# Filler matmuls on the tensor engine through the indexed-attention phase of a raw Bass two-layer step kernel

A Trainium2 kernel in raw Bass, reviewed for correctness before it was run.

## The reference

~~~python
import math
import jax, jax.numpy as jnp
from jax import lax
import numpy as np
D_MODEL = 1024
BATCH = 1
SEQ = 512
DEPTH = 2
DEC_BATCH = 1
DEC_SEQ = 32
PAST_LEN = 256
CHUNK = 64
HEAD_DIM = 64
N_HEADS_A = 8
N_HEADS_B = 8
WIDTH_A = N_HEADS_A * HEAD_DIM
WIDTH_B = N_HEADS_B * HEAD_DIM
MIX_WIDTH = WIDTH_A + WIDTH_B
IDX_HEADS = 8
IDX_DIM = 64
TOPK_MAX = 256
Q_BLOCK = 128
N_BUCKETS = 32
T5_MAX_DISTANCE = 128
D_FF = 2816
CONV_WIDTH = 3
EPS = 1e-6
PROJ_SPLITS = (WIDTH_A, WIDTH_A, WIDTH_A, WIDTH_B, WIDTH_B, WIDTH_B, IDX_HEADS * IDX_DIM, IDX_DIM, IDX_HEADS)
PROJ_WIDTH = 3 * WIDTH_A + 3 * WIDTH_B + IDX_HEADS * IDX_DIM + IDX_DIM + IDX_HEADS
kernel_name = "hybrid_stickbreaking_dsa_convffn_step"
def rms_norm(x, g):
    xf = x.astype(jnp.float32)
    y = xf * lax.rsqrt(jnp.mean(xf * xf, axis=-1, keepdims=True) + EPS)
    return (y * g.astype(jnp.float32)).astype(x.dtype)
def split_cols(a, sizes):
    out, start = [], 0
    for s in sizes:
        out.append(a[..., start:start + s])
        start += s
    return out
def to_blocks(a, bs):
    B, T = a.shape[:2]
    return a.reshape((B, T // bs, bs) + a.shape[2:]).swapaxes(0, 1)
def from_blocks(a):
    a = a.swapaxes(0, 1)
    return a.reshape((a.shape[0], a.shape[1] * a.shape[2]) + a.shape[3:])
def t5_bucket(rel):
    half = N_BUCKETS // 2
    max_exact = half // 2
    base = jnp.where(rel > 0, half, 0)
    n = jnp.abs(rel)
    large = max_exact + (jnp.log(jnp.maximum(n, 1).astype(jnp.float32) / max_exact)
                         / math.log(T5_MAX_DISTANCE / max_exact) * (half - max_exact)).astype(jnp.int32)
    large = jnp.minimum(large, half - 1)
    return base + jnp.where(n < max_exact, n, large)
def stick_breaking(q, k, v, q_pos, k_pos):
    B, T, H, dh = q.shape
    bs = min(Q_BLOCK, T)
    scale = dh ** -0.5
    def block(args):
        qb, pb = args
        z = jnp.einsum('bqhd,bkhd->bhqk', qb, k).astype(jnp.float32) * scale
        causal = (k_pos[None, :] < pb[:, None])[None, None]
        log_beta = jax.nn.log_sigmoid(z)
        log_1mb = jnp.where(causal, jax.nn.log_sigmoid(-z), 0.0)
        between = lax.cumsum(log_1mb, axis=3, reverse=True) - log_1mb
        w = jnp.where(causal, jnp.exp(log_beta + between), 0.0)
        return jnp.einsum('bhqk,bkhd->bqhd', w.astype(v.dtype), v)
    out = lax.map(block, (to_blocks(q, bs), q_pos.reshape(T // bs, bs)))
    return from_blocks(out)
def indexed_sparse_attention(q, k, v, qi, ki, wi, q_pos, k_pos, rel_bias, top_k):
    B, T, H, dh = q.shape
    L = k.shape[1]
    bs = min(Q_BLOCK, T)
    kf = k.reshape(B, L, H * dh)
    vf = v.reshape(B, L, H * dh)
    gather = jax.vmap(lambda a, i: a[i])
    def block(args):
        qb, qib, wib, pb = args
        s = jax.nn.relu(jnp.einsum('bqhd,bkd->bqhk', qib, ki).astype(jnp.float32) * IDX_DIM ** -0.5)
        score = jnp.einsum('bqhk,bqh->bqk', s, wib.astype(jnp.float32) * IDX_HEADS ** -0.5)
        admissible = (k_pos[None, :] // CHUNK) <= (pb[:, None] // CHUNK)
        score = jnp.where(admissible[None], score, -jnp.inf)
        _, idx = lax.top_k(score, top_k)
        sel_pos = k_pos[idx]
        valid = (sel_pos // CHUNK) <= (pb[None, :, None] // CHUNK)
        ks = gather(kf, idx).reshape(B, bs, top_k, H, dh)
        vs = gather(vf, idx).reshape(B, bs, top_k, H, dh)
        logits = jnp.einsum('bqhd,bqkhd->bqhk', qb, ks).astype(jnp.float32) * dh ** -0.5
        bias = rel_bias[t5_bucket(sel_pos - pb[None, :, None])].astype(jnp.float32)
        logits = logits + jnp.swapaxes(bias, 2, 3)
        logits = jnp.where(valid[:, :, None, :], logits, -jnp.inf)
        p = jax.nn.softmax(logits, axis=-1)
        return jnp.einsum('bqhk,bqkhd->bqhd', p.astype(vs.dtype), vs)
    out = lax.map(block, (to_blocks(q, bs), to_blocks(qi, bs), to_blocks(wi, bs), q_pos.reshape(T // bs, bs)))
    return from_blocks(out)
def conv_ffn(h, conv_state, w_up, conv_w, conv_b, w_down):
    T = h.shape[1]
    u = h @ w_up
    ext = jnp.concatenate([conv_state, u], axis=1)
    c = conv_b
    for i in range(CONV_WIDTH):
        c = c + ext[:, i:i + T] * conv_w[i]
    a, g = jnp.split(c, 2, axis=-1)
    y = (jax.nn.silu(g) * a) @ w_down
    return y, ext[:, ext.shape[1] - (CONV_WIDTH - 1):]
def trunk_layer(x, q_pos, caches, top_k, rel_bias, norm1, w_in, q_norm, k_norm, w_out, norm2, w_up, conv_w, conv_b, w_down):
    B, T, _ = x.shape
    h = rms_norm(x, norm1)
    a_q, a_k, a_v, b_q, b_k, b_v, i_q, i_k, i_w = split_cols(h @ w_in, PROJ_SPLITS)
    a_q = a_q.reshape(B, T, N_HEADS_A, HEAD_DIM)
    a_k = a_k.reshape(B, T, N_HEADS_A, HEAD_DIM)
    a_v = a_v.reshape(B, T, N_HEADS_A, HEAD_DIM)
    b_q = rms_norm(b_q.reshape(B, T, N_HEADS_B, HEAD_DIM), q_norm)
    b_k = rms_norm(b_k.reshape(B, T, N_HEADS_B, HEAD_DIM), k_norm)
    b_v = b_v.reshape(B, T, N_HEADS_B, HEAD_DIM)
    i_q = i_q.reshape(B, T, IDX_HEADS, IDX_DIM)
    new_rows = (a_k, a_v, b_k, b_v, i_k)
    if caches is None:
        ka, va, kb, vb, ki = new_rows
        conv_state = jnp.zeros((B, CONV_WIDTH - 1, 2 * D_FF), x.dtype)
    else:
        ka, va, kb, vb, ki = [jnp.concatenate([c, r], axis=1) for c, r in zip(caches[:5], new_rows)]
        conv_state = caches[5]
    k_pos = jnp.arange(ka.shape[1], dtype=jnp.int32)
    o_a = stick_breaking(a_q, ka, va, q_pos, k_pos)
    o_b = indexed_sparse_attention(b_q, kb, vb, i_q, ki, i_w, q_pos, k_pos, rel_bias, top_k)
    x = x + jnp.concatenate([o_a.reshape(B, T, WIDTH_A), o_b.reshape(B, T, WIDTH_B)], axis=-1) @ w_out
    f, conv_new = conv_ffn(rms_norm(x, norm2), conv_state, w_up, conv_w, conv_b, w_down)
    return x + f, new_rows + (conv_new,)
def setup_inputs(seed: int = 0) -> dict:
    key = jax.random.key(seed)
    ks = jax.random.split(key, 20)
    f32 = jnp.float32
    nrm = lambda k, shape, s=1.0: jax.random.normal(k, shape, f32) * s
    return {
        "x_prompt": nrm(ks[0], (BATCH, SEQ, D_MODEL)),
        "x_sample": nrm(ks[1], (DEC_BATCH, DEC_SEQ, D_MODEL)),
        "cache_a_k": nrm(ks[2], (DEPTH, DEC_BATCH, PAST_LEN, N_HEADS_A, HEAD_DIM)),
        "cache_a_v": nrm(ks[3], (DEPTH, DEC_BATCH, PAST_LEN, N_HEADS_A, HEAD_DIM)),
        "cache_b_k": nrm(ks[4], (DEPTH, DEC_BATCH, PAST_LEN, N_HEADS_B, HEAD_DIM)),
        "cache_b_v": nrm(ks[5], (DEPTH, DEC_BATCH, PAST_LEN, N_HEADS_B, HEAD_DIM)),
        "cache_idx_k": nrm(ks[6], (DEPTH, DEC_BATCH, PAST_LEN, IDX_DIM)),
        "state_ffn_conv": nrm(ks[7], (DEPTH, DEC_BATCH, CONV_WIDTH - 1, 2 * D_FF)),
        "rel_bias": nrm(ks[8], (N_BUCKETS, N_HEADS_B), 0.5),
        "norm1": 1.0 + nrm(ks[9], (DEPTH, D_MODEL), 0.01),
        "w_in": nrm(ks[10], (DEPTH, D_MODEL, PROJ_WIDTH), D_MODEL ** -0.5),
        "q_norm": 1.0 + nrm(ks[11], (DEPTH, HEAD_DIM), 0.01),
        "k_norm": 1.0 + nrm(ks[12], (DEPTH, HEAD_DIM), 0.01),
        "w_out": nrm(ks[13], (DEPTH, MIX_WIDTH, D_MODEL), MIX_WIDTH ** -0.5),
        "norm2": 1.0 + nrm(ks[14], (DEPTH, D_MODEL), 0.01),
        "w_up": nrm(ks[15], (DEPTH, D_MODEL, 2 * D_FF), D_MODEL ** -0.5),
        "conv_w": nrm(ks[16], (DEPTH, CONV_WIDTH, 2 * D_FF), CONV_WIDTH ** -0.5),
        "conv_b": nrm(ks[17], (DEPTH, 2 * D_FF), 0.01),
        "w_down": nrm(ks[18], (DEPTH, D_FF, D_MODEL), D_FF ** -0.5),
    }
def reference(x_prompt, x_sample, cache_a_k, cache_a_v, cache_b_k, cache_b_v, cache_idx_k, state_ffn_conv,
              rel_bias, norm1, w_in, q_norm, k_norm, w_out, norm2, w_up, conv_w, conv_b, w_down):
    t_p = x_prompt.shape[1]
    t_s = x_sample.shape[1]
    past = cache_a_k.shape[2]
    pos_p = jnp.arange(t_p, dtype=jnp.int32)
    pos_s = past + jnp.arange(t_s, dtype=jnp.int32)
    topk_p = min(TOPK_MAX, t_p // 4)
    topk_s = min(TOPK_MAX, (past + t_s) // 4)
    yp, ys = x_prompt, x_sample
    p_states, s_states = [], []
    for l in range(DEPTH):
        lw = (rel_bias, norm1[l], w_in[l], q_norm[l], k_norm[l], w_out[l], norm2[l], w_up[l], conv_w[l], conv_b[l], w_down[l])
        yp, st_p = trunk_layer(yp, pos_p, None, topk_p, *lw)
        caches = (cache_a_k[l], cache_a_v[l], cache_b_k[l], cache_b_v[l], cache_idx_k[l], state_ffn_conv[l])
        ys, st_s = trunk_layer(ys, pos_s, caches, topk_s, *lw)
        p_states.append(st_p)
        s_states.append(st_s)
    stk = lambda sts, i: jnp.stack([s[i] for s in sts], axis=0)
    p_a_k, p_a_v, p_b_k, p_b_v, p_idx_k, p_conv = [stk(p_states, i) for i in range(6)]
    s_a_k, s_a_v, s_b_k, s_b_v, s_idx_k, s_conv = [stk(s_states, i) for i in range(6)]
    return (yp, ys, p_a_k, p_a_v, p_b_k, p_b_v, p_idx_k, p_conv, s_a_k, s_a_v, s_b_k, s_b_v, s_idx_k, s_conv)
_drawn_inputs = setup_inputs
def setup_inputs(seed=0):
    import zlib
    import numpy as np
    out = dict(_drawn_inputs(seed))
    spreads = {}
    factors = {'q_norm': 8.0, 'k_norm': 6.074, 'norm2': 3.924, 'conv_b': 4.445}
    for name, (base, spread) in spreads.items():
        noise = np.random.default_rng([zlib.crc32(name.encode()), seed]).standard_normal(out[name].shape)
        drawn = base * np.exp(spread * noise) if base else spread * noise
        out[name] = __import__('jax').numpy.asarray(drawn.astype(out[name].dtype))
    for name, factor in factors.items():
        out[name] = (out[name] * factor).astype(out[name].dtype)
    return out
~~~

## The kernel before

This version passed the check below.

Parts that the change does not touch are left out, as marked.

~~~python
from contextlib import ExitStack
import math
import numpy as np
import concourse.bass as bass
from concourse import mybir
F32 = mybir.dt.float32
F32R = mybir.dt.float32r
BF16 = mybir.dt.bfloat16
ALU = mybir.AluOpType
ACT = mybir.ActivationFunctionType
P = 128
DM, SEQ, DEPTH, DEC, PAST = 1024, 512, 2, 32, 256
CHUNK, HD, NH, IDX_HEADS = 64, 64, 8, 8
DFF = 2816
EPS = 1e-6
N_BUCKETS, T5_MAX = 32, 128
TOK = SEQ + DEC
HALF = TOK // 2
KT = DM // P
PAIRS = NH // 2
QB = SEQ // P
KS = PAST + DEC
SKB = 3
TOPK_P = min(256, SEQ // 4)
TOPK_S = min(256, (PAST + DEC) // 4)
FT = DFF // P
PARTS = [8, 8, FT - 16]
UFT = 2 * FT
BIG = float(2.0 ** 100)
OUTSIDE = -3.0e38
TAKEN = -3.35e38
TAKEN_MAX = -3.2e38
EARLY = 3
AHEAD = KT - 2
X_CHUNKS = 4
LINE = 640
REL0 = 511
ZCAP = 40.0
COLS = [SEQ - c * P for c in range(QB)]
WOFF = [sum((b + 1) * P for b in range(c)) for c in range(QB + 1)]
def t5_bucket_of(rel):
    half, exact = N_BUCKETS // 2, N_BUCKETS // 4
    base = half if rel > 0 else 0
    n = abs(rel)
    if n < exact:
        return base + n
    large = exact + int(np.float32(np.log(np.float32(n / exact)) / np.float32(math.log(T5_MAX / exact)))
                        * np.float32(half - exact))
    return base + min(large, half - 1)
def constants():
    k, q = np.arange(P)[:, None], np.arange(P)[None, :]
    ident = (k == q)
    f = np.stack([ident, np.ones((P, P)), (k // HD == q // HD), (k + q == P - 1)]).astype(np.float32)
    neg = np.stack([-(k >= q).astype(np.float32), -np.ones((P, P))]).astype(np.float32)
    rep = (k % DEC == q % DEC) & (k < DEC)
    b = np.stack([ident, np.where(k >= q, -BIG, 0.0), rep]).astype(np.float32)
    hot = np.zeros((N_BUCKETS, LINE), np.float32)
    for r in range(LINE):
        hot[t5_bucket_of(r - REL0), r] = 1.0
    return f, neg, b, hot
class Events:
    def __init__(self, sem, keys, by=1):
        by_layer = keys if isinstance(keys, dict) else {l: keys for l in range(DEPTH)}
        self.sem = sem
        self.nth = {}
        for l in range(DEPTH):
            for k in by_layer[l]:
                assert (l, k) not in self.nth
                self.nth[(l, k)] = (len(self.nth) + 1) * by
        self.total = len(self.nth) * by
    def at(self, layer, key):
        return self.nth[(layer, key)]
    def last(self, layer, key):
        return self.nth[(layer - 1, key)]
def product(kind, i):
    return [("G", kind, i, 0), ("G", kind, i, 1)]
B_TILES = [(2 * p + e, b) for p in range(PAIRS) for b in range(QB) for e in range(2)] + [("s", 0), ("s", 1)]
def a_phase():
    fill = [("aq", 1), ("ak", 1), ("aq", 2), ("ak", 2), ("aq", 3), ("ak", 3), ("bv", 0), ("bv", 1), ("bv", 2)]
    halves = [half for u in fill for half in product(*u)]
    turn, leave = [("T", "av", PAIRS - 1), ("T", "ak", 0)], []
    def take():
        half = halves.pop(0)
        if half[3] == 1:
            leave.append(("E", *half[1:3]))
        return [half]
    def left():
        unit = leave.pop(0)
        if unit[1] in ("ak", "bv"):
            turn.append(("T", *unit[1:]))
        return [unit]
    def turned():
        return [turn.pop(0)] if turn else []
    s = []
    for h in range(NH - 2):
        s += [("AZ", h), ("AP", h)] + ([("AW", h // 2 - 1)] if h % 2 == 0 and h else []) + take() + take() + left() + [("TOPK", 1 + h % 2), ("AS", h)]
        s += (turned() if h % 2 == 0 else []) + [("AX", h)] + (turned() if h % 2 == 0 else [])
        s += take() + (left() if h % 2 else [])
        if h == NH - 3:
            s += turned()
    assert not halves and not leave
    bq, bk, bq1 = product("bq", 0), product("bk", 0), product("bq", 1)
    s += [("AZ", 6), ("AP", 6), ("AW", 2)] + turn + [bq[0], bq[1], ("E", "bq", 0), ("S", "bq", 0), ("AS", 6), ("AX", 6)]
    s += [("N", "bq", 0), ("Y", "bq", 0), bk[0], ("M", "bq", 0), ("W", "bq", 0), ("AZ", 7), ("AP", 7), bk[1], bq1[0]]
    s += [("E", "bk", 0), ("S", "bk", 0), ("TOPK", 1), ("AS", 7), ("AX", 7), ("N", "bk", 0), ("Y", "bk", 0), ("TOPK", 1)]
    s += [("ASZ",), ("AW", 3), bq1[1], ("ASP",), ("E", "bq", 1), ("ASS",), ("M", "bk", 0), ("W", "bk", 0), ("S", "bq", 1), product("bk", 1)[0], ("ASV",)]
    return s
def b_phase():
    n = len(B_TILES) // 2
    first, half, after = ({j: [] for j in range(n + 1)} for _ in range(3))
    for q in range(PAIRS - 1):
        p, j = q + 1, QB * q
        k = product("bk", p)
        first[j] += [("N", "bq", p), ("BR", j), ("Y", "bq", p), ("M", "bq", p)]
        half[j] += [k[0]] if q else []
        after[j] += [("W", "bq", p)]
        first[j + 1] += [("BR", j + 1)]
        half[j + 1] += [k[1], ("E", "bk", p)]
        after[j + 1] += [("S", "bk", p)]
        first[j + 2] += [("N", "bk", p), ("BR", j + 2), ("Y", "bk", p), ("M", "bk", p)]
        first[j + 3] += [("T", "bk", p - 1), ("BR", j + 3), ("W", "bk", p)]
        if p < PAIRS - 1:
            later = product("bq", p + 1)
            half[j + 2] += [later[0]]
            half[j + 3] += [later[1], ("E", "bq", p + 1)]
            after[j + 3] += [("S", "bq", p + 1)]
    last = QB * (PAIRS - 1)
    value = product("bv", PAIRS - 1)
    half[last - 1] += [value[0]]
    half[last] += [value[1], ("E", "bv", PAIRS - 1)]
    first[last] += [("T", "bk", PAIRS - 1)]
    first[last + 1] += [("T", "bv", PAIRS - 1)]
    half[last + 1] += [("G", "wo", 0, 0)]
    half[last + 3] += [("G", "wo", 1, 0)]
    for j in range(last, n):
        first[j] += [("BR", j)]
    for j in range(9):
        after[j] += [("TOPK", 1)]
    for j in range(KT // 2):
        after[9 + j // 2] += [("O", j)]
    s = []
    for j in range(n + 1):
        if j < n:
            s += [("BL", j), ("BX", 2 * j), ("BX", 2 * j + 1)]
        s += first[j] + half[j]
        if j >= 2 and B_TILES[2 * j - 4][1] == QB - 1:
            s += [("BV", (j - 2) // QB)]
        if j:
            s += [("BT", 2 * j - 2), ("BT", 2 * j - 1)]
        s += after[j]
    s += [("BV", "s")]
    return s
def layer_steps(l):
    halves = product("ik", 0)
    norm = [("R", 1), ("Y", "R", 1), ("M", "R", 1), ("E", "ik", 0)]
    s = [("LK", "i"), halves[0], halves[1], ("LG",)]
    s += product("iq", 0) + norm if l == 0 else norm + product("iq", 0)
    s += [("E", "iq", 0)] + product("iq", 1) + [("E", "iq", 1), ("kci",), ("LK", "a"), ("T", "ik", 0), ("IDX", 0, 0)]
    for p, unit in enumerate((("iq", 2), ("iq", 3), ("av", 0))):
        halves = product(*unit)
        s += [halves[0], ("IDX", p, 1), halves[1], ("E", *unit), ("IDX", p + 1, 0)]
    halves = product("av", 1)
    s += [("kc", "a"), ("LK", "b"), halves[0], ("IDX", PAIRS - 1, 1), halves[1]]
    flips = [[("flip", i) for i in range(a, b)] if l == 0 else [] for a, b in ((0, 4), (4, 8), (8, 10))]
    s += [("T", "av", 0), ("E", "av", 1), ("TOPK", 1)] + flips[0]
    s += product("av", 2) + [("T", "av", 1), ("E", "av", 2), ("kc", "b"), ("LK", "p"), ("TOPK", 1)] + flips[1]
    s += product("aq", 0) + flips[2] + [("T", "av", 2), ("E", "aq", 0), ("TOPK", 1)] + product("ak", 0) + [("E", "ak", 0), ("TOPK", 1)]
    s += product("av", 3) + [("E", "av", 3), ("par",), ("TOPK", 1)]
    s += a_phase()
    s += b_phase()
    s += [("O", j) for j in range(KT // 2, KT)]
    s += [("G", "wo", 0, 1), ("E", "wo", 0), ("X", 2, 0), ("G", "wo", 1, 1), ("E", "wo", 1), ("X", 2, 1)]
    for m in range(2, KT):
        s += product("wo", m) + [("E", "wo", m), ("X", 2, m)]
    f = 0
    for part, n in enumerate(PARTS):
        for j in range(n):
            if f + j == 0:
                s += product("ua", 0) + [("R", 2), ("Y", "R", 2), ("M", "R", 2), ("E", "ua", 0)]
            elif j:
                s += product("ua", f + j) + [("E", "ua", f + j)]
            s += product("ug", f + j) + [("E", "ug", f + j)]
            if j < n - 1:
                s += [("F", f + j)]
        f += n
        last = part == len(PARTS) - 1
        if not last:
            s += product("ua", f) + [("F", f - 1), ("E", "ua", f)]
        else:
            s += [("F", f - 1)]
        down = [product("wd", part * KT + m) for m in range(KT)]
        if last:
            down[0:2] = [[down[0][0], down[1][0], down[0][1]], [down[1][1]]]
        for m in range(KT):
            s += down[m]
            if last and l == DEPTH - 1 and m:
                s += [("YT", m - 1)]
            s += [("E", "wd", part * KT + m)]
            if last and m < AHEAD:
                s += [("X", 1, m)] if l < DEPTH - 1 else []
            if last and m == 2:
                s += [("tail",)]
    return s
def schedule():
    bodies = [layer_steps(l) for l in range(DEPTH)]
    units = [st[1:3] for st in bodies[0] if st[0] == "G" and st[3] == 1]
    nu = len(units)
    out = [(0, ("L", 0)), (0, ("L", 1)), (0, ("strip",))]
    out += [(0, ("X", 1, j)) for j in range(2)] + [(0, ("C", 0))] + [(0, ("X", 1, j)) for j in range(2, KT)]
    out += [(0, ("L", 2)), (0, ("C", 1)), (0, ("L", 3))]
    n = 0
    for l, body in enumerate(bodies):
        if l:
            out += [(l, ("X", 1, j)) for j in range(AHEAD, KT)]
        for st in body:
            out.append((l + 1, st) if st[:2] == ("X", 1) else (l, st))
            if st[0] == "G" and st[3] == 1:
                assert units[n % nu] == st[1:3]
                if n + 2 < DEPTH * nu:
                    out.append(((n + 2) // nu, ("C", n + 2)))
                if n + 4 < DEPTH * nu:
                    out.append(((n + 4) // nu, ("L", n + 4)))
                n += 1
    out.append((DEPTH - 1, ("YT", KT - 1)))
    return units, out
def ring_before(i, n, slots, total=None):
    if i >= slots:
        return True, i - slots
    return False, max(j for j in range(n) if j % slots == i % slots)
def trunk(nc, io, out):
    units, steps = schedule()
    NU = len(units)
    unit_no = {u: n for n, u in enumerate(units)}
    RAW, SPLIT = 2, 2
    def of_layers(wanted, name=lambda st: st):
        return {l: [name(st) for at, st in steps if at == l and wanted(st)] for l in range(DEPTH)}
    others = ("par", "kc", "kci", "T", "N", "tail", "YT")
    ends = of_layers(lambda st: st[0] in others or st[0] == "G" and st[3] == 1, lambda st: st[:3])
    uses = of_layers(lambda st: st[0] in others or st[0] == "G" and st[3] == 0, lambda st: st[:3])
    used = {st for l in uses for st in uses[l]}
    slot_of, slot_uses, wide_first = {}, [[] for _ in range(4)], {}
    for l in range(DEPTH):
        wide = uses[l].index(("G", "ua", 1))
        early = ("G", "iq", 1)
        narrow = [key for key in uses[l][:wide] if l or key != early]
        for n, key in enumerate(uses[l]):
# ... lines 247 to 257 left out
    with ctx:
        def sb(name, shape, dt=F32):
            return ctx.enter_context(nc.sbuf_tensor(name, shape, dt))
        def sem(name):
            return ctx.enter_context(nc.semaphore(name))
        x_t = sb("x_t", [P, KT, TOK])
        h_hi = sb("h_hi", [P, KT, TOK], F32R)
        h_lo = sb("h_lo", [P, KT, TOK], F32R)
        with ExitStack() as early:
            def eb(name, shape, dt=F32):
                return early.enter_context(nc.sbuf_tensor(name, shape, dt))
# ... lines 269 to 271 left out
        with ExitStack() as pro:
            x_nat = pro.enter_context(nc.sbuf_tensor("x_nat", [P, QB, DM], F32))
            xs_nat = pro.enter_context(nc.sbuf_tensor("xs_nat", [DEC, DM], F32))
# ... lines 275 to 294 left out
        ident, ones, head_ones, anti = (cf[:, i, :] for i in range(4))
        neg_tri_r, neg_ones_r = cr[:, 0, :], cr[:, 1, :]
        neg_tri, neg_ones = neg_tri_r.bitcast(F32), neg_ones_r.bitcast(F32)
        ident_b, causal_b, rep_b = (cb[:, i, :] for i in range(3))
        with ExitStack() as same:
            work = same.enter_context(nc.sbuf_tensor("work", [P, WOFF[QB]], F32))
# ... lines 301 to 322 left out
        U = TOK + 4
# ... lines 324 to 328 left out
        g_ps = [ctx.enter_context(nc.psum_tensor(f"g_ps{i}", [P, 2, 512], F32)) for i in range(2)]
        a_pair = [ctx.enter_context(nc.psum_tensor(f"a_ps{i}", [P, 2, 512], F32)) for i in range(2)]
        a_ps = [a_pair[i // 2][:, i % 2, :] for i in range(4)]
        slots = g_ps + a_pair
        def gslot(l, key):
            return slots[slot_of[(l, key)]]
        line_dram = nc.dram_tensor("bias_line", (NH, LINE), F32, kind="Internal").ap()
# ... lines 336 to 366 left out
        IB = QB + 1
# ... lines 368 to 421 left out
        def gview(l, key, parts=P):
            return gslot(l, key)[0:parts, :, 0:HALF]
        def halves(ap):
            return ap.rearrange("p (a b) -> p a b", a=2)
# ... lines 426 to 432 left out
        def unit_source(l, n):
# ... lines 434 to 444 left out
            else:
                W = NH * HD
# ... lines 447 to 466 left out
        ZB = [(0, 512), (512, 512), (1024, 256)]
        SPLIT_W = [512, COLS[1], 256]
# ... lines 469 to 495 left out
        def x_high(act, which, j):
            act.activation(prob_f(j), x_t[:, j, :], ACT.Copy, scale=gains[:, which - 1, j:j + 1])
            act.drain()
            act.activation(h_hi[:, j, :], prob_f(j), ACT.Copy).then_inc(xg_done.sem, 1)
        def squares(dve, j):
            part, total = sq[:, 0, :], sq[:, 1, :]
# ... lines 502 to 510 left out
        def x_low(pool, j):
            pool.tensor_tensor(h_lo[:, j, :], prob_f(j), h_hi[:, j, :].bitcast(F32), ALU.subtract).then_inc(x_split.sem, 1)
        def freed(eng, l, key):
            eng.sem_inc(g_free[slot_of[(l, key)]].sem, 1)
# ... lines 515 to 537 left out
        def v_product(pe, l, w, p):
# ... lines 539 to 543 left out
            for c in range(QB):
                for e in range(2):
                    d = slice(e * HD, (e + 1) * HD)
                    mm = pe.matmul(a_ps[3][d, c * P:SEQ], v_nat[:, c, p * P + e * HD:p * P + (e + 1) * HD], pair_weights(w, e, c),
                                   start=(c == 0), stop=(c == QB - 1), skip_group_check=True)
            mm.then_inc(o_full.sem, 1)
        def user_done(eng, l, kind, p):
# ... lines 551 to 572 left out
        def topk_rounds(dve, l):
# ... lines 574 to 580 left out
            for jobs, top in ((prompt, TOPK_P), (sample, TOPK_S)):
                for turn in range(top // 8):
# ... lines 583 to 588 left out
                    if turn < top // 8 - 1:
                        yield True
                for n, s, ex in jobs:
                    dve.tensor_scalar(ex, s, TAKEN_MAX, -BIG, ALU.is_gt, ALU.mult)
                dve.drain()
                dve.sem_inc(tk_done.sem, 1)
                yield True
        def o_evac(dve, l, w, h):
            dve.wait_ge(o_full.sem, o_full.at(l, (w, h)))
# ... lines 598 to 704 left out
        def _(act):
            act.wait_ge(pro_in, 112)
            act.wait_ge(pro_full, 1)
            act.activation(cache[0:NH, :, :].rearrange("p a b -> p (a b)")[:, 0:LINE].rearrange("p (a b) -> p a b", a=2),
                           g_ps[0][0:NH, :, 0:LINE // 2], ACT.Copy).then_inc(pro_bias, 1)
            act.wait_ge(pro_set, 1)
            act.preload_act_table_set("natural_log_exp_and_others")
# ... lines 712 to 918 left out
                    act.activation(y_rows[:, :, cols], g[:, 0, :].rearrange("p (t c) -> p t c", t=QB), ACT.Copy)
                    act.activation(y_smp[:, cols], g[0:DEC, 1, 0:P], ACT.Copy)
                    act.drain()
                    freed(act, l, st)
                    act.sem_inc(y_nat, 1)
        @block.tensor
        def _(pe):
            pe.wait_ge(pro_in, 112)
            for i in range(2):
                mm = pe.matmul(g_ps[0][0:NH, i, 0:LINE // 2], wts[0:N_BUCKETS, 0:NH], work[0:N_BUCKETS, i * LINE // 2:(i + 1) * LINE // 2], start=True, stop=True)
            mm.then_inc(pro_full, 1)
            for j in range(KT):
                g = a_pair[j % 2]
                if j >= 2:
                    pe.wait_ge(pro_free, j - 1)
                if j % (KT // X_CHUNKS) == 0:
                    pe.wait_ge(pro_x[j * X_CHUNKS // KT], 16)
                for t in range(QB):
                    pe.transpose(g[:, 0, t * P:(t + 1) * P], x_nat[:, t, j * P:(j + 1) * P], ident)
                pe.transpose(g[:, 1, 0:DEC], xs_nat[:, j * P:(j + 1) * P], ident[0:DEC, 0:DEC]).then_inc(pro_full, 1)
            for l, st in steps:
                k = st[0]
                if st[:3] in used:
                    g = gslot(l, st[:3])
                    if not (k == "G" and st[3] == 1):
                        slot = slot_of[(l, st[:3])]
                        mine = slot_uses[slot]
                        turn = mine.index((l, st[:3]))
                        first = wide_first[(l, slot)] == st[:3]
                        if slot == 2 and first:
                            pe.wait_ge(v_done.sem, v_done.at(l, ("R", 2)))
                        elif slot == 3 and first:
                            pe.wait_ge(o_out.sem, o_out.at(l, ("b", "s")))
                            pe.wait_ge(bt_out.sem, bt_out.at(l, ("s", 1)))
                        elif slot == 3 and turn == 0:
                            pe.wait_ge(pro_free, KT)
                        elif turn:
                            pe.wait_ge(g_free[slot].sem, g_free[slot].at(*mine[turn - 1]))
                if k == "G":
                    n = unit_no[(st[1], st[2])]
                    kind, i = units[n]
                    kt, c = unit_shape(n)
                    s = (l * NU + n) % SPLIT
                    if st[3] == 0:
                        pe.wait_ge(lo_done, l * NU + n + 1)
                    for j in range(st[3] * kt // 2, (st[3] + 1) * kt // 2):
                        xh, xl = h_hi[:, j, :], h_lo[:, j, :]
                        if kind == "ik":
                            pe.wait_ge(x_split.sem, x_split.at(l, ("X", 1, j)))
                        if (kind, i) == ("ua", 0):
                            pe.wait_ge(x_split.sem, x_split.at(l, ("X", 2, j)))
                        if kind == "wd":
                            xh, xl = act_hi[:, j, :], act_lo[:, j, :]
                            if i % KT == 0:
                                pe.wait_ge(a_lo.sem, a_lo.at(l, sum(PARTS[:i // KT]) + j))
                        if kind == "wo":
                            xh, xl = o_high(j), act_hi[:, j, :]
                            if i < 2:
                                pe.wait_ge(o_split.sem, o_split.at(l, j))
                        for a in range(2):
                            mov = slice(a * HALF, (a + 1) * HALF)
                            pe.matmul(g[0:c, a, 0:HALF], w_hi[:, s, j, 0:c], xh[:, mov], start=(j == 0), stop=False)
                            pe.matmul(g[0:c, a, 0:HALF], w_hi[:, s, j, 0:c], xl[:, mov], start=False, stop=False)
                        for a in range(2):
                            mov = slice(a * HALF, (a + 1) * HALF)
                            mm = pe.matmul(g[0:c, a, 0:HALF], w_lo[:, s, j, 0:c], xh[:, mov], start=False, stop=(j == kt - 1))
                    if st[3] == 1:
                        mm.then_inc(g_full.sem, 1)
                elif k == "par":
                    pe.wait_ge(par_in.sem, par_in.at(l, "p"))
                    for i in range(6):
                        mm = pe.transpose(g[:, 0, i * UFT:(i + 1) * UFT], par_nat[:, i, :], ident[0:UFT, 0:UFT])
                    mm.then_inc(g_full.sem, 1)
                elif k == "kc":
                    pe.wait_ge(cache_in[st[1]].sem, cache_in[st[1]].at(l, "k"))
                    for p in range(PAIRS):
                        for t in range(2):
                            mm = pe.transpose(g[:, p // 2, (p % 2) * 256 + t * P:(p % 2) * 256 + (t + 1) * P], cache[:, t, p * P:(p + 1) * P], ident)
                    mm.then_inc(g_full.sem, 1)
                elif k == "kci":
                    pe.wait_ge(cache_in["i"].sem, cache_in["i"].at(l, "k"))
                    for t in range(2):
                        mm = pe.transpose(g[:, 0, t * P:(t + 1) * P], cache[:, t, 0:P], ident)
                    mm.then_inc(g_full.sem, 1)
                elif k == "R":
                    if st[1] == 1:
                        if l:
                            pe.wait_ge(g_free[2].sem, g_free[2].last(l, slot_last[(2, l - 1)]))
                        pe.wait_ge(sqx_done.sem, sqx_done.at(l, st))
                    else:
                        pe.wait_ge(b_max.sem, b_max.at(l, btiles[-1]))
                        pe.wait_ge(sqx_done.sem, sqx_done.at(l, st))
                    for a in range(2):
                        mm = pe.matmul(a_ps[a][:, 0:HALF], ones, sq[:, 1, a * HALF:(a + 1) * HALF], start=True, stop=True)
                    mm.then_inc(r_full.sem, 1)
                elif k == "N":
                    st = ("S", *st[1:])
                    pe.wait_ge(sq_done.sem, sq_done.at(l, st))
                    for a in range(2):
                        mm = pe.matmul(g[:, a, 0:HALF], head_ones, sq_slot(st)[:, a * HALF:(a + 1) * HALF], start=True, stop=True)
                    mm.then_inc(g_full.sem, 1)
                elif k == "T":
                    kind, p = st[1], st[2]
                    if kind == "bk":
                        pe.wait_ge(r_done.sem, r_done.at(l, ("bk", p)))
                    else:
                        pe.wait_ge(e_done.sem, e_done.at(l, ("E", kind, p)))
                    c = HD + IDX_HEADS if kind == "ik" else P
                    src = rows_source(kind, p)[0:c]
                    for t in range(QB):
                        pe.transpose(g[:, 0, t * P:t * P + c], src[:, t * P:(t + 1) * P], ident[0:c, 0:c])
                    pe.transpose(g[0:DEC, 1, 0:c], src[:, SEQ:TOK], ident[0:c, 0:c]).then_inc(g_full.sem, 1)
                elif k == "tail":
                    pe.wait_ge(a_hi.sem, a_hi.at(l, FT - 1))
                    for j in range(4):
                        mm = pe.transpose(g[0:UFT, 0, j * P:(j + 1) * P], tails[:, j, :], ident)
                    mm.then_inc(g_full.sem, 1)
                elif k == "IDX":
                    p = st[1]
                    pe.wait_ge(e_done.sem, e_done.at(l, ("E", "iq", p)))
                    if st[1:] == (0, 0):
                        pe.wait_ge(ikdup.sem, ikdup.at(l, "i"))
                        pe.wait_ge(kc_done.sem, kc_done.at(l, "i"))
                        if l:
                            pe.wait_ge(o_out.sem, o_out.last(l, ("b", "s")))
                        pe.wait_ge(v_done.sem, v_done.at(l, ("R", 1)))
                        if l:
                            pe.wait_ge(g_free[3].sem, g_free[3].last(l, slot_last[(3, l - 1)]))
                        else:
                            pe.wait_ge(g_free[3].sem, g_free[3].at(l, ("G", "iq", 1)))
                    for b in idx_blocks(st[2]):
                        q0, w, nq = idx_shape(b)
                        for e in range(2):
                            i = itiles.index((p, b, e))
                            r = slice(e * HD, (e + 1) * HD)
                            if i >= 4:
                                pe.wait_ge(i_relu.sem, i_relu.at(l, itiles[i - 4 + (1 - e)]))
                            keys = ik_t[r, 0:w] if b < QB else iks_t[r, 0:w]
                            pe.matmul(a_ps[i % 4][0:nq, 0:w], q_t[r, q_slot("iq", p), q0:q0 + nq], keys, start=True, stop=True).then_inc(i_full.sem, 1)
                elif k == "AZ":
                    h = st[1]
                    p, e = divmod(h, 2)
                    pe.wait_ge(e_done.sem, e_done.at(l, ("E", "ak", p)))
                    if h == 0:
                        pe.wait_ge(i_relu.sem, i_relu.at(l, itiles[-1]))
                        pe.wait_ge(pro_turned, len(bias_tiles))
                    else:
                        pe.wait_ge(a_w.sem, a_w.at(l, h - 1))
                    r = slice(e * HD, (e + 1) * HD)
                    ks, q = k_t[r, k_slot("ak", p), :], q_t[r, q_slot("aq", p), :]
                    for c in range(QB):
                        z = z_view(c)
                        pe.matmul(z, ks[:, c * P:(c + 1) * P], q[:, c * P:SEQ], start=(c < 3), stop=False, skip_group_check=True)
                    for c in range(QB):
                        z = z_view(c)
                        mm = pe.matmul(z[:, 0:P], ident_b, causal_b, start=False, stop=False, skip_group_check=True)
                    mm.then_inc(az_full.sem, 1)
                elif k == "AS":
                    h = st[1]
                    pe.wait_ge(a_sp.sem, a_sp.at(l, (h, 1)))
                    last = w_view(work, QB - 1)
                    pe.matmul(z_view(3), neg_tri, last, start=False, stop=False, skip_group_check=True)
                    for c in (2, 1, 0):
                        pe.wait_ge(s_hi.sem, s_hi.at(l, (h, c)))
                        z = z_view(c)
                        pe.matmul(z[:, (3 - c) * P:], neg_ones, last, start=False, stop=False, skip_group_check=True)
                        for d in range(c, QB - 1):
                            mask = neg_tri_r if d == c else neg_ones_r
                            pe.matmul(z[:, (d - c) * P:], mask, w_view(sp_hi, d), start=False, stop=False, skip_group_check=True)
                    for c in (2, 1, 0):
                        if c == 2:
                            pe.wait_ge(s_lo.sem, s_lo.at(l, (h, 2)))
                        if c == 0:
                            pe.wait_ge(s_lo0.sem, s_lo0.at(l, h))
                        z = z_view(c)
                        for d in range(c, QB - 1):
                            mask = neg_tri_r if d == c else neg_ones_r
                            mm = pe.matmul(z[:, (d - c) * P:], mask, w_view(sp_lo, d), start=False, stop=(c == 0 and d == QB - 2), skip_group_check=True)
                    mm.then_inc(as_full.sem, 1)
                elif k == "flip":
                    i = st[1]
                    b, w = bias_tiles[i]
                    if i == 0:
                        pe.wait_ge(pro_line, 16 * (2 * NH + 1))
                        pe.wait_ge(i_relu.sem, i_relu.at(l, itiles[-1]))
                    if i >= 4:
                        pe.wait_ge(pro_turned, i - 3)
                    pe.matmul(turn_ps(i)[:, 0:w], anti, b, start=True, stop=True).then_inc(pro_turn, 1)
                elif k == "YT":
                    m = st[1]
                    pe.wait_ge(x_new.sem, x_new.at(l, ("wd", 2 * KT + m)))
# ... lines 1110 to 1116 left out
                elif k in ("ASZ", "ASS", "ASV"):
                    zs = [a_ps[0][:, 0:256], a_ps[0][:, 256:512], a_ps[1][0:DEC, 0:256]]
                    if k == "ASZ":
# ... lines 1120 to 1122 left out
                        for kb in range(SKB):
                            for p in range(PAIRS):
                                w = P if kb < 2 else DEC
                                pe.matmul(zs[kb][:, p * 64:(p + 1) * 64], ks_t["a"][:, p, kb * P:kb * P + w], q_smp[:, p, :, :],
                                          start=(p == 0 and kb != 1), stop=False, skip_group_check=True)
                        for h in range(NH):
                            mm = pe.matmul(zs[2][:, h * DEC:(h + 1) * DEC], ident_b[0:DEC, 0:DEC], causal_b[0:DEC, 0:DEC], start=False, stop=False, skip_group_check=True)
                        mm.then_inc(az_full.sem, 1)
                    elif k == "ASS":
                        pe.wait_ge(a_sp.sem, a_sp.at(l, ("s", 1)))
                        sps = [work[:, 0:256], work[:, 256:512], work[0:DEC, 512:768]]
                        pe.matmul(zs[0], neg_tri, sps[0], start=False, stop=False, skip_group_check=True)
                        pe.matmul(zs[0], neg_ones, sps[1], start=False, stop=False, skip_group_check=True)
                        pe.matmul(zs[0], neg_ones[0:DEC, :], sps[2], start=False, stop=False, skip_group_check=True)
                        pe.matmul(zs[1], neg_tri, sps[1], start=False, stop=False, skip_group_check=True)
                        pe.matmul(zs[1], neg_ones[0:DEC, :], sps[2], start=False, stop=True, skip_group_check=True)
                        pe.matmul(zs[2], neg_tri[0:DEC, 0:DEC], sps[2], start=False, stop=True, skip_group_check=True).then_inc(as_full.sem, 1)
                    else:
                        pe.wait_ge(a_w.sem, a_w.at(l, "s"))
# ... lines 1142 to 1148 left out
                elif k == "BL":
# ... lines 1150 to 1159 left out
                    if pair[0][0] == "s":
                        pe.wait_ge(kc_done.sem, kc_done.at(l, "b"))
                        pe.wait_ge(tk_done.sem, tk_done.at(l, "s"))
                        for half in range(2):
                            z = a_ps[half][:, 0:w]
                            for r in range(2):
                                p = 2 * half + r
                                pe.matmul(z[r * 64:(r + 1) * 64, :], q_smp[:, p, :, :], ks_t["b"][:, p, :], start=True, stop=False, skip_group_check=True)
                            pe.matmul(z, rep_b[0:DEC, :], excl_s[:], start=False, stop=True, skip_group_check=True).then_inc(bl_full.sem, 1)
                    else:
                        p = pair[0][0] // 2
                        if b == 0:
                            pe.wait_ge(r_done.sem, r_done.at(l, ("bk", p)))
                        for e in range(2):
                            r = slice(e * HD, (e + 1) * HD)
                            pe.matmul(a_ps[e][:, 0:w], q_t[r, q_slot("bq", p), b * P:(b + 1) * P], k_t[r, k_slot("bk", p), 0:w], start=True, stop=False)
                        for e in range(2):
                            pe.matmul(a_ps[e][:, 0:w], ident_b, excl[:, WOFF[b]:WOFF[b] + w], start=False, stop=True).then_inc(bl_full.sem, 1)
                elif k == "BT":
                    i = st[1]
# ... lines 1180 to 1192 left out
                    mm.then_inc(bt_full.sem, 1)
                elif k == "BV":
                    if st[1] != "s":
                        pe.wait_ge(bt_out.sem, bt_out.at(l, (2 * st[1] + 1, QB - 1)))
# ... lines 1197 to 1209 left out
        def _(dve):
# ... lines 1211 to 1221 left out
            for l, st in steps:
# ... lines 1223 to 1248 left out
                elif k in ("N", "R"):
# ... lines 1250 to 1252 left out
                    else:
                        dve.wait_ge(r_full.sem, r_full.at(l, st))
                        for a in range(2):
                            dve.tensor_scalar(va[:, a * HALF:(a + 1) * HALF], a_ps[a][:, 0:HALF], 1.0 / DM, EPS, ALU.mult, ALU.add)
                    dve.drain()
                    dve.sem_inc(v_done.sem, 1)
# ... lines 1259 to 1308 left out
                elif k == "E":
# ... lines 1310 to 1352 left out
                    else:
# ... lines 1354 to 1359 left out
                        for a in range(2):
                            lo = a * HALF
                            segs = [(lo, min(lo + HALF, SEQ), 2)] if a == 0 else [(lo, SEQ, 2), (SEQ, TOK, 4)]
                            for s0, s1, sh in segs:
                                dve.tensor_tensor(u[:, s0 + sh:s1 + sh], g[:, a, s0 - lo:s1 - lo], rstd[:, s0:s1], ALU.mult)
# ... lines 1365 to 1460 left out
                elif k == "BR":
# ... lines 1462 to 1464 left out
                    dve.reciprocal(stat[:, c:c + 2, 3:4], stat[:, c:c + 2, 2:3]).then_inc(b_rcp.sem, 1)
                elif k == "BV":
                    o_evac(dve, l, "b", st[1])
                elif k == "O":
# ... lines 1469 to 1495 left out
_OUT = [("y_p", (1, SEQ, DM)), ("y_s", (1, DEC, DM)),
# ... lines 1497 to 1502 left out
def kernel(**inputs):
# ... lines 1504 to 1515 left out
    for name, a in data.items():
        arrays["in_" + name] = a
        io[name] = nc.dram_tensor("in_" + name, a.shape, mybir.dt.from_np(a.dtype), kind="ExternalInput").ap()
    out = {}
    for name, shape in _OUT:
        ap = nc.dram_tensor("out_" + name, shape, F32, kind="ExternalOutput").ap()
# ... lines 1522 to 1532 left out
~~~

## The change

The change aims to keep the tensor engine's clock from dropping while the indexed attention phase waits on softmax work. It adds a `Z` step that issues runs of float32r matmuls on resident operands, at pair iterations 1, 8, 11, 12 and 15 and around the last value product. The results go to columns 272 to 511 of the second bank of `g_ps[0]`, which the projection views (`0:HALF`) do not use. Nothing reads those results, so the step takes no semaphore and increments none.

~~~diff
--- before.py
+++ after.py
@@ -73,8 +73,10 @@
     def last(self, layer, key):
         return self.nth[(layer - 1, key)]
 def product(kind, i):
     return [("G", kind, i, 0), ("G", kind, i, 1)]
+FILL = {1: 20, 8: 8, 11: 8, 12: 20, 15: 6}
+FILL_END, FILL_OUT = 8, 12
 B_TILES = [(2 * p + e, b) for p in range(PAIRS) for b in range(QB) for e in range(2)] + [("s", 0), ("s", 1)]
 def a_phase():
     fill = [("aq", 1), ("ak", 1), ("aq", 2), ("ak", 2), ("aq", 3), ("ak", 3), ("bv", 0), ("bv", 1), ("bv", 2)]
     halves = [half for u in fill for half in product(*u)]
@@ -139,17 +141,19 @@
     for j in range(KT // 2):
         after[9 + j // 2] += [("O", j)]
     s = []
     for j in range(n + 1):
+        if j in FILL:
+            s += [("Z", FILL[j])]
         if j < n:
             s += [("BL", j), ("BX", 2 * j), ("BX", 2 * j + 1)]
         s += first[j] + half[j]
         if j >= 2 and B_TILES[2 * j - 4][1] == QB - 1:
             s += [("BV", (j - 2) // QB)]
         if j:
             s += [("BT", 2 * j - 2), ("BT", 2 * j - 1)]
         s += after[j]
-    s += [("BV", "s")]
+    s += [("Z", FILL_END), ("BV", "s"), ("Z", FILL_OUT)]
     return s
 def layer_steps(l):
     halves = product("ik", 0)
     norm = [("R", 1), ("Y", "R", 1), ("M", "R", 1), ("E", "ik", 0)]
@@ -1010,8 +1014,11 @@
                         pe.wait_ge(sqx_done.sem, sqx_done.at(l, st))
                     for a in range(2):
                         mm = pe.matmul(a_ps[a][:, 0:HALF], ones, sq[:, 1, a * HALF:(a + 1) * HALF], start=True, stop=True)
                     mm.then_inc(r_full.sem, 1)
+                elif k == "Z":
+                    for _ in range(st[1]):
+                        pe.matmul(g_ps[0][:, 1, HALF:2 * P * 2], neg_ones_r, h_hi[:, 0, HALF:2 * P * 2], start=True, stop=True, skip_group_check=True)
                 elif k == "N":
                     st = ("S", *st[1:])
                     pe.wait_ge(sq_done.sem, sq_done.at(l, st))
                     for a in range(2):
~~~

## The check

The check is the build for the chip, then a run in the instruction-level simulator with its race detector on. The run must end, and the outputs must be finite and agree with the reference within bounds. The ways it can end:

A. it passes
B. a data race: two accesses to the same memory (SBUF, PSUM or DRAM) that nothing orders, a PSUM bank conflict among them
C. a semaphore race: a wait that different increments can meet, or an increment or clear that is not ordered with a wait and can change what the wait sees
D. deadlock or hang: instructions wait on each other for ever, whether the build finds the cycle, the simulator stops, or the run times out
E. NaN or inf turns up in an output or on the way
F. wrong values: finite, but they differ from the reference by more than the check allows
G. a read of memory that was never written or still holds another tile's data, or an access out of bounds
H. the build refuses the kernel: no space, an operand or instruction that the hardware rules do not allow, or a check of the builder such as low-precision accumulation
I. the chip stops the program with an error

## The review, before the run

**PSUM bank of `g_ps[0][:, 1, :]` (least trusted).** The filler writes `g_ps[0][:, 1, HALF:2 * P * 2]`, columns 272 to 511. Projections, `N` and `T` use columns from 0 of the same 2 KiB bank. The columns are disjoint but the bank is shared. `("Z", n)` is not in `used`, so the `g_free` wait is skipped and the branch has no wait of its own.

The Trainium skill's "PSUM — Partial Sum Buffer" states two rules that apply. Two engines must not touch one bank and quadrant at once, even at different columns. A starting matmul clears the written-bits of the whole bank in the quadrants it writes.

**Who holds slot 0 at each filler.** Before `("G","ua",1)` the uses appear to alternate over two slots. `narrow` drops `("G","iq",1)` in layer 0 only, so the parity should flip between layers. Counting uses in layer 1 order gives:
- `G bk 1` is 42 and `N bq 1` is 43.
- `G bq 3` is 50 and `N bk 3` is 54.
- `G bv 3` is 56, `G wo 0` is 59 and `G wo 1` is 60.

If each ring starts at slot 0, slot 0 holds the even uses in layer 0 and the odd uses in layer 1.

**Bank conflict.**
- In layer 1, iteration 0 issues `BL 0`, then `N bq 1` into slot 0. There is no `BT` at j=0, so the next PE work is `Z(20)`.
- The vector engine starts reading `N` from both banks once `g_full` rises. Twenty 240-column writes to bank 1 follow on PE with nothing ordering them after that read. The wait on `g_free` comes only with the next real use of the slot.
- In layer 0, `Z(8)` follows `G bq 3` half 1, whose evacuation `E bq 3` may still be running. Only the hidden `BT` waits might order it.
- With the opposite parity, the `N bq 1` conflict moves to layer 0.

**Open accumulation groups.** Several products are split across filler runs:
- `bk 1` half 0 closes `a_phase` and half 1 is at j=1, with `Z(20)` between.
- `bv 3` has halves at 11 and 12, with `Z(20)` between.
- `wo 0` opens at 13 and `wo 1` at 15. Both stay open over `Z(8)` and `Z(12)` at the end.

The two open `wo` groups must occupy different narrow slots, so one is in `g_ps[0]` whatever the parity. Each filler has `start=True` and clears that group's bits. The second half has `start=(j == 0)` false, so its first matmul into bank 1 overwrites. K-tiles 0 to 3 are lost for tokens 272 to 543.

The sample path shows that the simulator clears whole banks. `start=(p == 0 and kb != 1)` relies on one start to clear the bits of all 512 columns. `skip_group_check=True` skips the group check but does not protect the data. Even without a race report, `y_p`, `y_s` and probably `p_b_k` would be wrong by far more than rounding.

**Address-level overlap.** No reader of columns 272 to 511 is live in this phase. `kc` uses them earlier, and its evacuation precedes later reuse of the slot. Safe.

**`h_hi[:, 0, 272:512]`.** It is read while it still holds the first norm's operand. The next write is `X 2, 0`, which follows `E wo 0` and so a `g_full` raised after every filler in PE order. `o_high(0)` cannot alias it, because `O 0` runs before `bv 3` reads `h_hi`. Safe.

**Operands.** `neg_ones_r` and `h_hi` are both float32r. The shapes are [128,128] and [128,240], output [128,240], inside one bank. Both were written long before. Safe.

**Semaphores and hangs.** `Z` neither waits nor increments, so no count moves. `ends`, `uses` and the `st[3]` tests are guarded by kind. The visible branches of the other engines ignore an unknown kind. No deadlock is seen.

**NaN and bounds.** Finite operands go to an unread region. Safe.

Two independent faults exist. The race detector should report the unordered bank access before any output is compared. If it judged overlap by address only, the lost partial sums would surface as wrong values.

A 3%, B 54%, C 1%, D 1%, E 1%, F 36%, G 1%, H 2%, I 1%.

Forecast: B.

## The result

The version failed with a data race.

~~~text
PsumBankConflict: PSUM bank conflict (core 0): DVE READ(g_ps0) and the earlier PE WRITE(g_ps0) both use PSUM bank 1, partitions 0-31, and nothing orders them: the earlier instruction is PE instruction #1850 and engine DVE is only synchronized with PE instructions through #1836. Two engines may not access one 2048-byte PSUM bank within the same 32-partition quadrant at the same time, reads included and whether or not their bytes overlap (here partitions 0-127 on PE and 0-127 on DVE): the bank is one single-ported RAM per partition and the hardware does not arbitrate. On trn2 the NEFF runs to completion and NRT reports TRAINIUM_NC_ERROR_TYPE_PSUM_COLLISION (NRT_EXEC_COMPLETED_WITH_ERR, code 1004), a colliding read can return corrupted data and a colliding Activation or DVE write is mostly dropped; measured for every pairing of a PE write, an Activation read or write and a DVE read or write in one block, clean across quadrants and across banks. Order the two with a semaphore wait, or put them on different banks. (neuron-cc's scheduler fences such pairs, in a pass concourse does not run; Tile serializes the accesses to each PSUM bank.)
Prior Instruction I-5658 :  PE Matmult out=[dt.float32@g_ps0_set+784:[[1024, 128], [1, 240]]] in=[dt.float32r@h_hi_set+272:[[4352, 128], [1, 240]], dt.float32r@cr_set+128:[[256, 128], [1, 128]]] start_tensor_calc=True stop_tensor_calc=True tile_size=(128, 128) tile_position=(0, 0) 
Current Instruction I-16987 : DVE TensorTensor wait:S[sq_done]>=6 out=[dt.float32@nraw_set:[[544, 128], [1, 544]]] in=[dt.float32@g_ps0_set:[[1024, 128], [512, 2], [1, 272]], dt.float32@rstd_set:[[544, 128], [1, 544]]] op=AluOpType.mult 
~~~

## The repair

A later version passed the same check. Against the failing version:

~~~diff
--- before.py
+++ after.py
@@ -68,20 +68,20 @@
                 assert (l, k) not in self.nth
                 self.nth[(l, k)] = (len(self.nth) + 1) * by
         self.total = len(self.nth) * by
     def at(self, layer, key):
         return self.nth[(layer, key)]
     def last(self, layer, key):
         return self.nth[(layer - 1, key)]
 def product(kind, i):
     return [("G", kind, i, 0), ("G", kind, i, 1)]
-FILL = {1: 20, 8: 8, 11: 8, 12: 20, 15: 6}
-FILL_END, FILL_OUT = 8, 12
+IDLE = {1: (18, ("bk", 1)), 12: (18, ("bv", PAIRS - 1)), 15: (6, ("wo", 0))}
+IDLE_END, IDLE_OUT = (10, ("wo", 0)), (14, ("wo", 1))
 B_TILES = [(2 * p + e, b) for p in range(PAIRS) for b in range(QB) for e in range(2)] + [("s", 0), ("s", 1)]
 def a_phase():
     fill = [("aq", 1), ("ak", 1), ("aq", 2), ("ak", 2), ("aq", 3), ("ak", 3), ("bv", 0), ("bv", 1), ("bv", 2)]
     halves = [half for u in fill for half in product(*u)]
     turn, leave = [("T", "av", PAIRS - 1), ("T", "ak", 0)], []
     def take():
         half = halves.pop(0)
         if half[3] == 1:
             leave.append(("E", *half[1:3]))
@@ -136,29 +136,29 @@
     half[last + 3] += [("G", "wo", 1, 0)]
     for j in range(last, n):
         first[j] += [("BR", j)]
     for j in range(9):
         after[j] += [("TOPK", 1)]
     for j in range(KT // 2):
         after[9 + j // 2] += [("O", j)]
     s = []
     for j in range(n + 1):
-        if j in FILL:
-            s += [("Z", FILL[j])]
+        if j in IDLE:
+            s += [("Z", *IDLE[j])]
         if j < n:
             s += [("BL", j), ("BX", 2 * j), ("BX", 2 * j + 1)]
         s += first[j] + half[j]
         if j >= 2 and B_TILES[2 * j - 4][1] == QB - 1:
             s += [("BV", (j - 2) // QB)]
         if j:
             s += [("BT", 2 * j - 2), ("BT", 2 * j - 1)]
         s += after[j]
-    s += [("Z", FILL_END), ("BV", "s"), ("Z", FILL_OUT)]
+    s += [("Z", *IDLE_END), ("BV", "s"), ("Z", *IDLE_OUT)]
     return s
 def layer_steps(l):
     halves = product("ik", 0)
     norm = [("R", 1), ("Y", "R", 1), ("M", "R", 1), ("E", "ik", 0)]
     s = [("LK", "i"), halves[0], halves[1], ("LG",)]
     s += product("iq", 0) + norm if l == 0 else norm + product("iq", 0)
     s += [("E", "iq", 0)] + product("iq", 1) + [("E", "iq", 1), ("kci",), ("LK", "a"), ("T", "ik", 0), ("IDX", 0, 0)]
     for p, unit in enumerate((("iq", 2), ("iq", 3), ("av", 0))):
         halves = product(*unit)
@@ -1010,20 +1010,21 @@
                             pe.wait_ge(g_free[2].sem, g_free[2].last(l, slot_last[(2, l - 1)]))
                         pe.wait_ge(sqx_done.sem, sqx_done.at(l, st))
                     else:
                         pe.wait_ge(b_max.sem, b_max.at(l, btiles[-1]))
                         pe.wait_ge(sqx_done.sem, sqx_done.at(l, st))
                     for a in range(2):
                         mm = pe.matmul(a_ps[a][:, 0:HALF], ones, sq[:, 1, a * HALF:(a + 1) * HALF], start=True, stop=True)
                     mm.then_inc(r_full.sem, 1)
                 elif k == "Z":
+                    idle = gslot(l, ("G", *st[2]))
                     for _ in range(st[1]):
-                        pe.matmul(g_ps[0][:, 1, HALF:2 * P * 2], neg_ones_r, h_hi[:, 0, HALF:2 * P * 2], start=True, stop=True, skip_group_check=True)
+                        pe.matmul(idle[:, 1, HALF:SEQ], neg_ones_r, h_hi[:, 0, HALF:SEQ], start=False, stop=False, skip_group_check=True)
                 elif k == "N":
                     st = ("S", *st[1:])
                     pe.wait_ge(sq_done.sem, sq_done.at(l, st))
                     for a in range(2):
                         mm = pe.matmul(g[:, a, 0:HALF], head_ones, sq_slot(st)[:, a * HALF:(a + 1) * HALF], start=True, stop=True)
                     mm.then_inc(g_full.sem, 1)
                 elif k == "T":
                     kind, p = st[1], st[2]
                     if kind == "bk":
~~~

## Which parts matter

Each of these was run through the same check:

- only the part of the repair at lines 1019 to 1020 (from `for _ in range(st[1]):`) of the failing version: was refused by the build ("IndexError: tuple index out of range /   line 1537, in kernel: trunk(nc, io, out) /   line 928, in trunk: @block.tensor")
- the repair without its part at lines 1019 to 1020 (from `for _ in range(st[1]):`) of the failing version: failed with a data race, as before

## Why

The `Z` branch writes a fixed bank with no ordering against its users. `("Z", n)` is not in `used`, so PE skips the `g_free` wait. The branch waits on nothing and writes `g_ps[0][:, 1, HALF:2 * P * 2]`. No other step of this phase uses those columns, but the second bank of `g_ps[0]` also holds results that DVE must still evacuate.

**Which filler met which read.** The DVE instruction writes `nraw` from `g_ps0` and waits on `sq_done` at 6.
- The `S` steps of layer 0 run bq 0, bk 0, bq 1, bk 1, bq 2, bk 2, bq 3, bk 3. The sixth is `S bk 2`.
- `nraw` is one buffer of 544 columns, and a wait of 6 fits the seventh evacuation, `E bq 3` of layer 0.
- `b_phase` puts `("G","bq",3,1)` and `E bq 3` in `half[7]`. The `BT` steps 12 and 13 and `after[7]` follow, and iteration 8 opens with `Z(8)`.
- The filler's offset of 784 is 512 + 272, the start of its slice in the second bank.

PE therefore finishes the product and runs on into the filler. The evacuation is ordered after PE only through #1836, while the filler is #1850. Columns 0 to 271 and 272 to 511 do not overlap. The rule is per bank and quadrant, so the pair conflicts anyway.

The earlier `Z(20)` at iteration 1 of layer 0 drew no report. By the same slot count, `g_ps[0]` then held `bk 1` between its halves: its previous user had been waited for and no reader was due.

**What the repair does.** Each filler now names a product whose first half has been issued and whose second half has not: `bk 1` at 1, `bv 3` at 12, `wo 0` at 15 and before the last `BV`, `wo 1` after it. `idle = gslot(l, ("G", *st[2]))` picks that product's slot in either layer. PE waited on `g_free` before the first half, and the next reader waits for the `g_full` raised by the second half. The filler lies between the two in PE's program order, so the conflict is really ordered, not hidden from the checker.

Iterations 8 and 11 open with no half-finished product, so no open product there reserves a slot for PE. Those fillers are dropped.

`start=False` serves another purpose. Inside an open group, `start=True` would clear the written-bits of the bank, and the second half's first matmul would overwrite the partial sum. The failing version did that too, for example to `bk 1` in layer 0. The race ended the run first, so no run shows the wrong values.

**What the runs of parts decide.** The tables without the new body still fail with a data race, so dropping 8 and 11 is not enough while the bank is fixed. That run's text is not shown. By the slot count the candidates include `N bq 1` at iteration 1 and `T bk 2` at iteration 12 of layer 1. The body alone cannot build, because `st[2]` does not exist in a two-element `Z`. Both parts are thus needed together.

The changed counts (20 to 18, 8 to 10, 12 to 14, and so on) and `SEQ` in place of `2 * P * 2`, both 512, do not bear on the fault.

**Not settled.** The slot change and `start=False` were never tried apart. The slot tables and the `E` and `BT` waits are left out above, so the trip rests on the counts here, which agree with the message.

## On a chip

Yes, it can do harm: by the tool message and the Trainium skill's "PSUM — Partial Sum Buffer", a PE write that meets a DVE read in one bank and quadrant raises a collision, ends with code 1004 and can return corrupted data; whether the two overlap on a given run depends on timing. By the same page, the `start=True` fillers inside open groups would lose partial sums with no error at all, though no run shows this.

## The review in hindsight

The review was right. The deciding step was to set aside the disjoint columns and ask who holds the bank at each filler: "The columns are disjoint but the bank is shared", together with the remark that `Z` is not in `used` and so takes no `g_free` wait. Its use count put `G bq 3` at 50, in slot 0 in layer 0. Its second bullet under the bank conflict, "`Z(8)` follows `G bq 3` half 1, whose evacuation `E bq 3` may still be running", is the pair that the counts identify in the tool message.

It led with the `N bq 1` conflict, which by its own parity lies in layer 1 and so comes later than the layer 0 pair. That order did not affect the forecast.

It also separated the cleared written-bits as a second fault and reasoned that the race would be reported first. The outcome agrees. The wrong values it predicted from that second fault remain untested, but the repair's `start=False` inside open groups is consistent with it.

## What to carry to other kernels

When filler or warm-up matmuls are added, treat the whole PSUM bank as the shared object: unused columns of a bank that another engine still has to read are not free. For each place where the filler is issued, name who holds that bank in every layer or ring parity, and the wait that orders the filler after the last reader and before the next one. In a bank owned by a half-finished product on the same engine, check too that the filler keeps off the product's columns and does not start a group in its quadrants, because a starting matmul clears the written-bits of the bank in the quadrants it writes.
